# A change to a kernel

A Trainium2 kernel in raw Bass. Each change is traced through the code before it is run; then its result is given, and at the end why.

## The inputs

From the reference program:

~~~python
D_MODEL = 2048
BATCH = 1
SEQ = 256
DEPTH = 1
POOL_WIDTH = 1024
POOL_GROUPS = 4
POOL_WINDOWS = (2, 4, 8, 16)
POOL_GROUP_DIM = POOL_WIDTH // POOL_GROUPS
CONF_WIDTH = 1024
CONF_KERNEL = 31
SCONV_WIDTH = 1024
SCONV_KERNEL = 3
N_BRANCH = 3
OFF_POOL = POOL_WIDTH
OFF_CONF = OFF_POOL + 2 * CONF_WIDTH
OFF_SCONV = OFF_CONF + 3 * SCONV_WIDTH
D_IN = OFF_SCONV + N_BRANCH * D_MODEL
D_FF = 5504
FFN_KERNEL = 3
EPS = 1e-6
DEPTH_2 = 2
GRID_W = 64
CTX_LEN = 256
HD = 64
H_A = 8
D_A = H_A * HD
H_B = 12
HKV_B = 4
D_B = H_B * HD
KV_B = HKV_B * HD
H_C = 6
NOPE_C = 128
ROPE_DIM = 64
QK_C = NOPE_C + ROPE_DIM
V_C = 128
D_C = H_C * V_C
Q_LORA = 768
KV_LORA = 512
D_MIX = D_A + D_B + D_C
N_IN = 3 * D_A + D_B + 2 * KV_B + Q_LORA + KV_LORA + ROPE_DIM + D_MIX
NA_ROWS = 8
NA_COLS = 16
SW_WINDOW = 128
SW_BLOCK = 128
Q_BLOCK = 128
ROPE_BASE = 10000.0
ADA_SCALE = 0.5
NEG_INF = -1e30
_drawn_inputs = setup_inputs
def setup_inputs(seed=0):
    out = dict(first_inputs(seed))
    for name, value in second_inputs(seed + 1).items():
        if name != "x":
            out[name + "_2"] = value
    return out
def setup_inputs(seed=0):
    import zlib
    import numpy as np
    out = dict(_drawn_inputs(seed))
    spreads = {}
    factors = {'gate_b': 8.0,
     'pool_scale': 2.673,
     'conf_conv_b': 4.894,
     'conf_ln_g': 3.374,
     'conf_ln_b': 8.0,
     'ctx_2': 3.242,
     'norm_w_2': 8.0,
     'b_ada_2': 8.0,
     'qn_a_2': 8.0,
     'kn_a_2': 8.0,
     'rpb_a_2': 8.0,
     'qn_b_2': 8.0,
     'kn_b_2': 8.0,
     'sink_b_2': 8.0,
     'qa_norm_2': 8.0,
     'kva_norm_2': 8.0,
     'w_qb_2': 4.386,
     'qn_c_2': 8.0,
     'kn_c_2': 8.0}
    for name, (base, spread) in spreads.items():
        noise = np.random.default_rng([zlib.crc32(name.encode()), seed]).standard_normal(out[name].shape)
        drawn = base * np.exp(spread * noise) if base else spread * noise
        out[name] = __import__('jax').numpy.asarray(drawn.astype(out[name].dtype))
    for name, factor in factors.items():
        out[name] = (out[name] * factor).astype(out[name].dtype)
    return out
~~~

## The kernel

This version passes the check below. Parts that the changes do not touch are left out, as marked.

~~~python
from contextlib import ExitStack
import numpy as np
import concourse.bass as bass
from concourse import mybir
F32 = mybir.dt.float32
F32R = mybir.dt.float32r
ALU = mybir.AluOpType
ACT = mybir.ActivationFunctionType
AX_X = mybir.AxisListType.X
P = 128
D = 2048
S = 256
KD = D // P
EPS = 1e-6
SLOTS = 8
HI_SLOTS = 4
QW = 8 * P
BANKS = 4
# ... lines 19 to 21 left out
LATE = 3
# ... lines 23 to 25 left out
KB = BR // P
# ... lines 27 to 32 left out
FF_CH = D_FF // P
FF_GROUP = 8
FF_GROUPS = FF_CH // FF_GROUP
FF_REST = FF_CH - FF_GROUPS * FF_GROUP
# ... lines 37 to 46 left out
NA_ROWS, NA_COLS = 8, 16
# ... lines 48 to 53 left out
def weave(quarters, mods, before=0, lags=(0, 1, 2)):
    out, pos, cpos, a, n = [], 0, 0, 0, len(quarters)
    out = [dict(pre=[], mods=[], rows=[], fold=[], add=[]) for _ in range(n)]
    for t, (nq, m) in list(enumerate(zip(quarters, mods), 0)):
# ... lines 58 to 74 left out
    return out
FFN_WEAVE = [weave([2] * 2 * FF_GROUP + [1] * KD, m, lags=(0, 3, 4)) for m in MOD_GROUPS]
# ... lines 77 to 84 stand in the diff
ROWS0, _n = {}, 0
for _name, _m in ROW_MODS.items():
# ... lines 87 to 91 left out
OUT_WEAVE = weave([2] * KD, MOD_OUT)
# ... lines 93 to 118 left out
Q0, T0 = {}, {}
# ... lines 120 to 124 left out
def _banks():
    banks, free, last = [], [], {}
    for name, _, nt in PHASES:
        for t in range(nt):
            ts = len(banks)
# ... lines 130 to 136 left out
BANK, FREE = _banks()
# ... lines 138 to 144 left out
    for name, nq, _ in PHASES:
# ... lines 146 to 148 left out
        elif name in ("z0", "z1"):
            l = int(name[1])
            own = {pos for e in Z_WEAVE[l] for pos, _ in e["pre"] + e["mods"]}
        elif name in ROW_WEAVE or name in ("c1", "out0"):
# ... lines 153 to 186 left out
def repeat(eng, count, body, peel=0):
# ... lines 188 to 199 left out
def build(nc, stream, xT, ctxT, params, consts, natten, out):
    c_dram = nc.dram_tensor("c_dram", (2, P * KD), F32, kind="Internal").ap()
    resid = nc.dram_tensor("resid_dram", (P, KD * 2 * S), F32, kind="Internal").ap()
    KIB = 1024
    at = {}
    top = [(nc.sbuf_base + 31) // 32 * 32]
    def region(name, size):
        at[name] = top[0]
# ... lines 208 to 229 left out
    thirdcat = sb("thirdcat", [KB, 2 * S], F32R, "q")
    glu = sb("glu", [KB, S], F32, "q", 16 * KIB)
    conv = sb("conv", [KB, S], F32, "q", 24 * KIB)
    qkv = sb("qkv", [12, 2 * S], F32, "q")
# ... lines 234 to 270 left out
    sq = sb("sq", [4, 2 * S], F32, "work", 0)
# ... lines 272 to 274 left out
    tmp = sb("tmp", [2, 2 * S], F32, "work", 12 * KIB)
    arow = sb("arow", [2, 512], F32, "q", 34 * KIB)
    sig = sb("sig", [2, S], F32, "work", 0)
    half = sb("half", [4, S], F32, "work", 2 * KIB)
# ... lines 279 to 285 left out
    csq = sb("csq", [4, 2 * S], F32, "q", 12 * KIB)
# ... lines 287 to 293 left out
    with ExitStack() as ctx:
        psum = ctx.enter_context(nc.psum_tensor("psum", [P, 8, 512], F32))
        def sem(name):
            return ctx.enter_context(nc.semaphore(name))
        raw_in = [sem(f"raw_in{i}") for i in range(SLOTS)]
        hi_ready = sem("hi_ready")
        lo_ready = sem("lo_ready")
        weights_used = sem("weights_used")
        psum_free = sem("psum_free")
# ... lines 303 to 317 left out
        ctx_in = sem("ctx_in")
        vector_stage = sem("vector_stage")
# ... lines 320 to 325 stand in the diff
        cat_tmp = sem("cat_tmp")
        cat_hi = sem("cat_hi")
        cat_lo = sem("cat_lo")
        sig_ready = sem("sig_ready")
        sig_used = sem("sig_used")
# ... lines 331 to 335 left out
        piece_lo = sem("piece_lo")
# ... lines 337 to 385 left out
        norm2_rst = sem("norm2_rst")
        h2_tmp = sem("h2_tmp")
# ... lines 388 to 393 stand in the diff
        h_lo = sem("h_lo")
        ones = cv("ones")
        halves = cv("halves")
        jobs = []
        src_no = cat_no = pair_no = 0
        def job(name, srcs, n, width, scale=(), cat=(), after=None, roped=False, eps=EPS, at_=None, pairs=None):
# ... lines 400 to 406 left out
        def whole(ap):
            return (ap, ones, 0, P)
# ... lines 409 to 411 left out
        JOBS_OF = {}
# ... lines 413 to 416 left out
        def rst_of(j, p0=0, p1=P):
# ... lines 418 to 429 left out
        def running(name, acc, c, dst, pairs=None, eps=EPS):
# ... lines 431 to 436 left out
        group("final", lambda: running("final", racc[:, 1, S:2 * S], S, fin_rst[:, :]))
# ... lines 438 to 443 stand in the diff
                group("hc1", lambda: running("hc1", racc[:, 0, S:2 * S], S, fin_rst[:, :], (1, 1)))
            def heads(base, count, pname, width, roped):
                for k in range(count):
# ... lines 447 to 453 left out
                heads(0, 6, "qn_b", chunks_w(l), True)
                heads(6, 2, "kn_b", 2 * S, True)
# ... lines 456 to 462 stand in the diff
            group(f"ckv{l}", lambda: lora("ckv", 6, 4, "kva_norm", ckvcat, 0))
# ... lines 464 to 469 stand in the diff
                                  (f"kpe{l}", [cqk[:, KR, 0:S]]),
# ... lines 471 to 478 left out
        def projections(name, l):
            w = chunks_w(l)
            tiles_, items = [], {}
            def at_(u, *item):
                items.setdefault(u, []).append(item)
# ... lines 484 to 493 left out
            if name in "ab":
                nt = 12 if name == "a" else 10
                nq_, nv_ = (4, 4) if name == "a" else (6, 2)
                for t in range(nt):
                    at = ROW_WEAVE["a0"][t]["pos"] if name + str(l) == "a0" else 2 * t
# ... lines 499 to 502 left out
            else:
                for t in range(11):
                    tiles_.append((Q0[f"c{l}"] + (C1_WEAVE if l else ROW_WEAVE["c0"])[t]["pos"], 2, 8, hcat, 0, 2 * S if t < 5 else w, qkv, t + 6 if t < 5 else t - 5))
                for t in range(12):
                    tiles_.append((Q0[f"kvb{l}"] + t, 1, 4, ckvcat, 0, 2 * S, cqk if t < 6 else qkv, KN + t if t < 6 else t - 6))
                for t in range(9):
# ... lines 509 to 523 stand in the diff
                for m in range(7):
                    at_(k0 + 3 + m, "cat", cq, m)
# ... lines 526 to 536 left out
                for i in range(9):
                    at_(q0_ + i + 1, "csq", n0 + 7 + i)
                    at_(q0_ + i + 2, "col", n0 + 7 + i)
                    if i % 3 == 0:
# ... lines 541 to 547 stand in the diff
            return tiles_, [items.get(u, []) for u in range(steps)]
        CSQS = 16
        csqs = []
        for l in range(LAYERS):
# ... lines 552 to 556 left out
            for i in range(9):
                t, m = i // 3, i % 3
                if m == 0:
                    csqs.append(dict(l=l, src=psum[:, BANK[T0[f"qb{l}"] + i], 0:w_], sel=halves[:, 0::HD],
                                     col=40, width=w_, group=3 + t, tile=23 + i, psum=True))
# ... lines 562 to 568 left out
        Y_PLACE = KD - Y_EARLY
        tiles_of_c = [projections("c", l)[0] for l in range(LAYERS)]
        def copied(first, t):
            return first + t + 1 + BANKS
        pairs, PAIRS_OF = [], {}
        biases = []
        def pair_of(l, kind, c, qt):
            q0 = P * qt
            ctx_q = qt >= 2
            k0, nk = (S, S) if ctx_q else (0, 2 * S)
# ... lines 579 to 627 left out
        PIECE = {"pooled": 0, "sconv": 8, "acc": 16, "ffn": 32}
        XT = {"wo": 0, "ffn": KD, "out0": 2 * KD, "out1": 3 * KD + 1}
        RS = {"ln": 0, "wo": KB, "ctx": KB + KD, "ffn": KB + 2 * KD, "out0": KB + 3 * KD}
        SIG = {"conf": 0, "sconv": 8, "br_c": 16, "br_a": 32, "br_b": 48, "ffn": 64, "z0": 64 + FF_CH, "z1": 64 + FF_CH + KD}
# ... lines 632 to 639 left out
        def _(sp):
# ... lines 641 to 662 left out
            def load(n0, i):
                for k in range(SLOTS):
                    n = n0 + SLOTS * i + k
                    sp.wait_ge(weights_used, n + 1)
                    src = stream[n] if isinstance(n, int) else \
# ... lines 668 to 689 left out
        def _(act):
            def hi(c, d=0):
# ... lines 692 to 698 left out
                act.activation(whi[:, c % HI_SLOTS, 0:n], raw[:, slot, 0:n], ACT.Copy).then_inc(hi_ready, 1)
# ... lines 700 to 704 left out
            def squares(j, a, b):
                J = jobs[j]
                if J["name"] in SPLIT:
                    n, i = J["src0"], 2 * (split_no(j) % 2)
                    act.wait_ge(sq_used, n - (j > 0 and jobs[j - 1]["name"] in SPLIT))
                    act.activation(sq[:, i, 0:J["width"]], J["srcs"][0][0], ACT.Square)
                    act.drain()
                    act.activation(sq_hi[:, i + 1, 0:J["width"]], sq[:, i, 0:J["width"]], ACT.Copy).then_inc(sq_split, 1)
                    return
                for m in range(a, b):
                    ap, _, p0, p1 = J["srcs"][m]
                    n = J["src0"] + m
                    if n >= 4:
# ... lines 718 to 723 stand in the diff
                act.activation(r, r, ACT.Sqrt).then_inc(sqrt_ready, 1)
            def cat_hi_part(J, m):
                _, parts, cat, k = J["cat"][m]
# ... lines 727 to 734 left out
            def run_job(j):
                J = jobs[j]
# ... lines 737 to 745 left out
            def of_tile(func, dst, bank, s, d, no, nb, bias=0.0, width=S, scale=1.0, c0=0, done=sig_ready):
                act.wait_ge(weights_used, s + d + SLOTS + 1)
                act.wait_ge(sig_used, no + nb + 1)
                act.activation(dst[:, no % 2, 0:width], psum[:, bank, c0:c0 + width], func, bias=bias,
                               scale=scale).then_inc(done, 1)
# ... lines 751 to 786 left out
            def conf(i):
                for k in range(8):
# ... lines 789 to 794 left out
                    if k % 4 == 3:
# ... lines 796 to 798 left out
                        act.activation(sig[:, no % 2, :], half[:, 0, :], ACT.Sigmoid).then_inc(sig_ready, 1)
# ... lines 800 to 802 left out
            for k in range(16):
                hi(C0["pool"] + k + AHEAD)
                if k % 2 == 1:
                    t = k // 2
                    act.wait_ge(weights_used, Q0["pool"] + k + SLOTS + 1)
                    if t >= 2:
                        act.wait_ge(piece_ready, PIECE["pooled"] + t - 1)
                    act.activation(pool_input(t)[:, PADW:], psum[:, (T0["pool"] + t) % BANKS, 0:S],
                                   ACT.Copy).then_inc(pool_copied, 1)
                    act.drain().then_inc(psum_free, 1)
                    if t:
                        piece(PIECE["pooled"] + t - 1, 0, thirdcat, t - 1, 0)
            def sconv(i):
                for k in range(24):
                    s, d = Q0["sconv"] + k, 24 * i
                    hi(C0["sconv"] + k + AHEAD, d)
# ... lines 819 to 826 stand in the diff
            sconv(1)
            for k in range(2):
                hi(C0["mix"] + k + AHEAD)
                act.wait_ge(weights_used, Q0["mix"] + k + SLOTS + 1)
# ... lines 831 to 834 left out
            def branch(name, r):
                def body(i):
                    for k in range(24):
                        s, d = Q0[name] + k, 24 * i
                        hi(C0[name] + k + AHEAD, d)
                        if k % 3 == 1:
                            t = k // 3
                            of_tile(ACT.Identity, right, (T0[name] + 2 * t) % BANKS, s, d, SIG[name] + t, 8 * i,
                                    bias=pv("gate_b", 8 * i + (KD * r + t)), c0=S, done=right_ready)
                        if k % 3 == 2:
# ... lines 845 to 850 stand in the diff
                            piece(PIECE["acc"] + k // 3 - 1, 8 * i, hcat, 8 * i + k // 3 - 1, S)
                    if name == "br_b":
                        piece(PIECE["acc"] + 7, 8 * i, hcat, 8 * i + 7, S)
# ... lines 854 to 878 left out
            def y_hi(l, g):
# ... lines 880 to 883 left out
                at = (a + Y_PLACE) % KD
# ... lines 885 to 901 left out
            def ffn(weave_, c0, cb, n, g=0, at_=None, wide=None):
                for t, e in enumerate(weave_):
                    if wide is not None and 0 < t <= 2 * n:
                        ts = T0["ffn"] + 32 * wide + t - 1
# ... lines 906 to 936 left out
                act.wait_ge(x_tile, XT["ffn"] + k + 1)
# ... lines 938 to 946 left out
            def norm_extra(t):
                k = t - 2
                if 0 <= k < KD:
                    act.wait_ge(h2_tmp, k + 1)
                    act.activation(hcat[:, k, S:2 * S], h2_stage(k), ACT.Copy).then_inc(h2_hi, 1)
# ... lines 952 to 956 left out
            def projected(name, l):
                tiles_, items = projections(name, l)
                first = T0[f"{name}{l}"]
                for u, (s, nq) in enumerate(t[0:2] for t in tiles_):
# ... lines 961 to 965 left out
                    if nq == 2:
# ... lines 967 to 973 stand in the diff
                        n, C = it[1], csqs[it[1]]
                        if n == CSQS * l:
                            ckv = jobs[JOBS_OF[f"ckv{l}"][0]]
                            act.wait_ge(cat_lo, ckv["cat0"] + len(ckv["cat"]))
                        if C["psum"]:
                            act.wait_ge(weights_used, tiles_of_c[l][C["tile"]][0] + SLOTS + 1)
                        else:
                            act.wait_ge(psum_free, copied(first, C["tile"]))
                        if n >= 4:
                            act.wait_ge(csq_used, n - 3)
                        act.activation(csq[:, n % 4, 0:C["width"]], C["src"], ACT.Square).then_inc(csq_ready, 1)
                    elif it[0] in ("kfin", "qfin"):
                        col_root(l, it[1] + (3 if it[0] == "qfin" else 0))
                    elif it[0] == "vt":
                        n = it[1]
                        act.wait_ge(vt_ready, n + 1)
                        act.activation(vtok[:, :, vts[n][1]:vts[n][1] + P],
                                       psum[:, 7, :].rearrange("p (t c) -> p t c", t=4),
                                       ACT.Copy).then_inc(vt_used, 1)
                    elif it[0] == "cat" and it[2] < len(jobs[it[1]]["cat"]):
                        cat_hi_part(jobs[it[1]], it[2])
# ... lines 995 to 1000 stand in the diff
                minus, total, sink = column("minus", no), column("total", no), column("sink", no)
# ... lines 1002 to 1021 left out
            def gate(l, z):
                name, t = Z_TILE[l][z]
                of_tile(ACT.Tanh, tmp, BANK[T0[name] + t], SQ[C0[name] + 2 * t + 1], 0, SIG[f"z{l}"] + z, 0,
                        width=chunks_w(l), scale=0.5)
            def z_beside(kind, l, carry):
                name, us = f"z{kind}{l}", PAIRS_OF[f"{kind}{l}"]
                at = beside(kind, l)
# ... lines 1029 to 1094 left out
        def _(vec):
            def fence():
                vec.drain()
# ... lines 1098 to 1108 left out
            def tile_done(s, d):
                vec.wait_ge(weights_used, s + d + SLOTS + 1)
# ... lines 1111 to 1123 left out
            def deviation(j, between=None):
                J = jobs[j]
# ... lines 1126 to 1142 left out
            def cat_chunk(j, m):
                J = jobs[j]
# ... lines 1145 to 1243 left out
            def piece_low(n, cat, k, c0, loff):
                vec.wait_ge(piece_hi, n + 1)
                vec.tensor_tensor(cat[:, k, c0 + loff:c0 + loff + S], tmp[:, n % 2, 0:S], cat[:, k, c0:c0 + S].bitcast(F32),
                                  ALU.subtract).then_inc(piece_lo, 1)
# ... lines 1248 to 1250 left out
            for k in range(16):
                lo(C0["pool"] + k + AHEAD)
                if k % 2 == 1:
# ... lines 1254 to 1259 left out
                    shift, m, src = 1, 0, u
                    while shift < POOL_WINDOWS[t // 2]:
# ... lines 1262 to 1264 left out
                        shift, src = 2 * shift, upad[:, m, :]
                    vec.wait_ge(piece_lo, n + 1)
# ... lines 1267 to 1273 left out
            def sconv(i):
                for k in range(24):
                    s, d = Q0["sconv"] + k, 24 * i
                    lo(C0["sconv"] + k + AHEAD, d)
                    if i == 0 and k == 1:
                        piece_low(PIECE["pooled"] + KB - 1, thirdcat, KB - 1, 0, S)
                    c = k // 6
# ... lines 1281 to 1293 stand in the diff
                            fence()
                            axpy(half[:, 1, lag:S], half[:, 0, 0:S - lag], pv("sconv_w", w0 + 2 - lag))
# ... lines 1296 to 1305 stand in the diff
            vec.wait_ge(piece_lo, PIECE["sconv"] + KB - 1 + 2)
            piece_low(PIECE["sconv"] + KB - 1, hcat, KB - 1, S, 2 * S)
            for k in range(2):
                lo(C0["mix"] + k + AHEAD)
                for m in range(4):
                    t = 4 * k + m
                    vec.wait_ge(mixed_hi, t + 1)
                    vec.scalar_tensor_tensor(hcat[:, KB + t, 3 * S:4 * S], psum[:, BANK[T0["mix"] + t], 0:S],
                                             pv("pool_scale", t), hcat[:, KB + t, S:2 * S].bitcast(F32), ALU.mult,
                                             ALU.subtract).then_inc(psum_free, 1)
            vec.drain().then_inc(mixed_lo, 1)
            def branch(name):
                def body(i):
                    for k in range(24):
                        s, d = Q0[name] + k, 24 * i
                        lo(C0[name] + k + AHEAD, d)
                        if k % 3 == 1:
                            t = k // 3
                            vec.wait_ge(right_ready, SIG[name] - SIG["br_c"] + t + 8 * i + 1)
                            vec.tensor_tensor(right[:, t % 2, :], psum[:, (T0[name] + 2 * t) % BANKS, 0:S],
                                              right[:, t % 2, :], ALU.add).then_inc(psum_free, 1)
                            vec.drain().then_inc(logit_ready, 1)
                        if k % 3 == 2:
# ... lines 1329 to 1339 stand in the diff
                            elif name == "br_a":
                                vec.tensor_tensor(acc, acc, dst, ALU.add)
                            else:
                                n = PIECE["acc"] + t
                                vec.wait_ge(piece_lo, n + 8 * i + 1)
                                vec.tensor_tensor(tmp[:, n % 2, 0:S], acc, dst, ALU.add).then_inc(piece_ready, 1)
# ... lines 1346 to 1387 left out
            def y_lo(l, g):
                a, b = YCAT[g]
                w, at = chunks_w(l), (a + Y_PLACE) % KD
# ... lines 1391 to 1393 left out
            def mean_squares(l, g):
                n, bank = 6 * l + g, col_bank(g)
# ... lines 1396 to 1487 left out
                        vec.tensor_tensor(ada_t[:, c, j:j + 4], row_sum[:, c, :], pv("b_ada", j, 4), ALU.add)
            def ffn(weave_, c0, q0, t0, cb, block0, n, g=0, at_=None, wide=None):
# ... lines 1490 to 1495 stand in the diff
                    tile_done(s, 0)
                    if t < 2 * n:
                        c, v, cd = t // 2, t % 2, FF_GROUP * g
                        dst = half[:, 2 * v + c % 2, :]
                        w0 = ((cd + (cb + c)) * 2 + v) * FF_K
                        if wide is None:
                            vec.tensor_tensor(up[:, :], psum[:, (t0 + t) % BANKS, 0:S], rst_of(JOBS_OF["norm2"][0]),
                                              ALU.mult).then_inc(psum_free, 1)
                        else:
                            vec.wait_ge(up_right, 2 * FF_GROUP * (wide - 1) + t + 1)
                            vec.tensor_tensor(up[:, :], psum[:, (t0 + t) % BANKS, 0:S], tmp[:, t % 2, S:2 * S],
                                              ALU.add).then_inc(psum_free, 1)
# ... lines 1508 to 1843 left out
        def _(pe):
            def weight(c, col, n=P):
                return whi[:, c % HI_SLOTS, col:col + n], wlo[:, SQ[c] % SLOTS, col:col + n]
            def tile(s, d, ts, td, cat, c0, loff, width, nq=2, nch=8, k0=0, ready=None, beside_=None, rows=(), rows_made=None, made=0):
                pe.wait_ge(psum_free, FREE[ts] + td)
                dst = psum[:, BANK[ts], 0:width]
                for q in range(nq):
                    pe.wait_ge(lo_ready, s + q + d + 1)
                    if ready:
                        ready(q)
                    for k in range(nch):
                        kk = (k0 + 8 * q + k) % KD
                        h, l_ = weight(s + q, P * k)
                        pe.matmul(dst, h, cat[:, kk, c0:c0 + width], start=(q == 0 and k == 0), stop=False)
                        pe.matmul(dst, h, cat[:, kk, c0 + loff:c0 + loff + width], start=False, stop=False)
                        if rows and q == nq - 1 and k == nch - 1:
                            pe.wait_ge(rows_made, made + rows[-1][1] + 1)
                        last = pe.matmul(dst, l_, cat[:, kk, c0:c0 + width], start=False,
                                         stop=(q == nq - 1 and k == nch - 1))
                        if k == nch - 1:
                            last.then_inc(weights_used, 1 + (len(rows) if q == nq - 1 else 0))
                        if beside_ and k % 4 == 3:
                            beside_(2 * q + k // 4)
# ... lines 1867 to 1875 left out
            def wide_chunk(s, bank, c0, k, kk, first, last):
                h, l_ = weight(s, P * k)
                both = hcat[:, kk, :].rearrange("p (l t c) -> p t l c", l=2, t=2)[:, c0 // S, :, :]
                pe.matmul(psum[:, bank, :].rearrange("p (l c) -> p l c", l=2), h, both, start=first, stop=False)
                return pe.matmul(psum[:, bank, 0:S], l_, both[:, 0, :], start=False, stop=last)
            def tiles(name, count, step, cat, c0, loff, width, skip=0, k0=0, wide=False):
                def body(i, t0=0):
                    for t in range(t0, step):
                        if wide:
                            wide_tile(C0[name] + 2 * t, 2 * step * i, T0[name] + t, step * i, c0, k0=k0)
                            continue
                        tile(C0[name] + 2 * t, 2 * step * i, T0[name] + t, step * i, cat, c0, loff, width, k0=k0)
                if not skip:
                    repeat(pe, count // step, body)
                else:
                    body(0, skip)
                    with pe.Fori(1, count // step) as i:
                        body(i)
# ... lines 1894 to 1911 left out
            def first_two(name, ready):
                s, t, width = C0[name], T0[name], S
                pe.wait_ge(psum_free, FREE[t + 1])
                def one(tile_, kk):
                    h, l_ = weight(s + 2 * tile_ + kk // 8, P * (kk % 8))
# ... lines 1917 to 1937 left out
            def ctx_part(tile_, q):
# ... lines 1939 to 1941 left out
                for k in range(8):
                    kk = 8 * q + k
                    h, l_ = weight(s, P * k)
# ... lines 1945 to 1947 left out
            def sums(j, a, b):
                J = jobs[j]
# ... lines 1950 to 1955 left out
                if J["name"] in SPLIT:
                    i = 2 * (split_no(j) % 2)
                    pe.wait_ge(sq_ready, J["src0"] + 1)
                    pe.matmul(dst, halves_r[:, :], sq_hi[:, i + 1, 0:w], start=True, stop=False)
                    pe.matmul(dst, halves_r[:, :], sq_hi[:, i, 0:w], start=False, stop=True).then_inc(sq_used, 1)
                    return
                for m in range(a, b):
# ... lines 1963 to 1969 stand in the diff
                sums(j, 0, len(jobs[j]["srcs"]))
            def cat_ready(j):
                J = jobs[j]
                pe.wait_ge(cat_lo, J["cat0"] + len(J["cat"]))
            pe.sem_inc(weights_used, SLOTS)
            HC = (hcat, 0, 2 * S, S)
            pe.wait_ge(psum_free, 1)
            for kk in range(KD):
                if kk % 8 == 0:
                    pe.wait_ge(lo_ready, kk // 8 + 1)
                pe.wait_ge(xg_lo, kk + 1)
                h, l_ = weight(kk // 8, P * (kk % 8))
# ... lines 1982 to 1984 left out
                if kk % 8 == 7:
                    last.then_inc(weights_used, 1)
# ... lines 1987 to 1989 left out
            tiles("conf", 16, 4, hcat, S, 2 * S, S, skip=2)
            pe.wait_ge(consts_in, 32)
# ... lines 1992 to 1998 stand in the diff
                pe.wait_ge(lo_ready, s + 1)
                for m in range(4):
                    t = 4 * k + m
                    pe.wait_ge(psum_free, FREE[T0["mix"] + t])
                    dst = psum[:, BANK[T0["mix"] + t], 0:S]
                    for c in range(2):
                        h, l_ = weight(s, P * (2 * m + c))
                        src = thirdcat[:, 2 * (t // 2) + c, :]
                        pe.matmul(dst, h, src[:, 0:S], start=(c == 0), stop=False)
# ... lines 2008 to 2019 stand in the diff
                    body(i)
# ... lines 2021 to 2026 left out
            pe.wait_ge(piece_lo, PIECE["acc"] + 2)
            branch("br_c", hcat, S, 2 * S, 0)
            pe.wait_ge(mixed_lo, 1)
            branch("br_a", hcat, S, 2 * S, KB)
            pe.wait_ge(vector_stage, STAGE["third_cat"])
# ... lines 2032 to 2052 stand in the diff
                            if first and kk == 0:
                                pe.wait_ge(lo_ready, q0 + t + d + 1)
                            if halved:
                                last = down_chunk((t0 + t) % BANKS, q0 + t, kk, kk == 0, not first)
                                continue
                            h, l_ = weight(q0 + t, P * kk)
                            dst = psum[:, (t0 + t) % BANKS, 0:S]
                            pe.matmul(dst, h, thirdcat[:, kk, 0:S], start=(kk == 0), stop=False)
                            pe.matmul(dst, h, thirdcat[:, kk, S:2 * S], start=False, stop=False)
                            last = pe.matmul(dst, l_, thirdcat[:, kk, 0:S], start=False, stop=not first)
                        if not first:
                            last.then_inc(weights_used, 1)
            def ffn(weave_, c0, q0, t0, cb, block0, n, g=0, at_=None, first=None, wide=False, group=None):
                def ready(k):
# ... lines 2067 to 2072 stand in the diff
                        wide_tile(s, dc, t0 + t, td, S)
                    elif t < 2 * n:
# ... lines 2075 to 2082 stand in the diff
                            tile(s, dc, t0 + t, td, thirdcat, 0, S, S, nq=1, nch=n)
                    mod_fold(e, block0)
                    mod_quarters(e["mods"], q0, 0)
# ... lines 2086 to 2096 left out
            def projected(name, l):
                tiles_, items = projections(name, l)
                first = T0[f"{name}{l}"]
                for u, (s, nq, nch, cat, k0, w) in enumerate(t[0:6] for t in tiles_):
# ... lines 2101 to 2103 left out
                    ready = None
                    if name == "a" and l and u == 4:
                        ready = lambda q: pe.wait_ge(h_lo, jobs[JOBS_OF["hc1"][0]]["pair0"] + 4 * q + 4 + 2)
# ... lines 2107 to 2212 left out
            def token_sums(j):
                J = jobs[j]
# ... lines 2215 to 2328 left out
        def _(pool):
# ... lines 2330 to 2380 left out
            pool.drain().then_inc(sq_ready, 1)
# ... lines 2382 to 2389 left out
            pool.drain()
            repeat(pool, 4, wo)
# ... lines 2392 to 2398 stand in the diff
            pool.drain().then_inc(sq_ready, 1)
            def ffn_group(g):
                for c in range(FF_GROUP):
# ... lines 2402 to 2412 left out
            pool.wait_ge(weights_used, Q0["wo"] + 31 + SLOTS + 1)
# ... lines 2414 to 2424 left out
            pool.drain().then_inc(sq_ready, 2)
# ... lines 2426 to 2434 left out
            def crow0_load(half_):
                src = c_dram[:, QW * half_:QW * half_ + QW].unsqueeze(0).to_broadcast([P, 2, QW])
                pool.dma_start(crow0[:, :, :], src).then_inc(crow0_in, 16)
            def rope(l, n):
# ... lines 2439 to 2441 left out
                pool.tensor_tensor(t, t, cv("sin"), ALU.mult)
                pool.tensor_tensor(ropes[r], ropes[r], cv("cos"), ALU.mult)
# ... lines 2444 to 2449 stand in the diff
                pool.dma_start(r, X[:, :, 0:S]).then_inc(spilled, 16)
                if l == 0:
# ... lines 2452 to 2457 left out
                for n in range(len(JOBS_OF[f"b{l}"])):
                    rope(l, n)
# ... lines 2460 to 2465 stand in the diff
                    pool.dma_start(crow[:, :], c_dram[0].unsqueeze(0).to_broadcast([P, P * KD])).then_inc(crow_in, 16)
                for a, b, done in ((0, 8, 4), (8, KD, len(YCAT))):
# ... lines 2468 to 2471 left out
                if l == 0:
# ... lines 2473 to 2476 left out
                    pool.drain().then_inc(sq_ready, 1)
                    add_square(RS["out0"] + KD, KD % 2, 0, racc[:, 0, S:2 * S])
                    pool.drain().then_inc(sq_ready, 1)
# ... lines 2480 to 2522 left out
        qa, ka, va, qb, kb, vb, cq, ckv, kpe, z = np.split(
            u, [512, 1024, 1536, 2304, 2560, 2816, 3584, 4096, 4160], axis=1)
# ... lines 2525 to 2602 left out
    dc = np.clip(c[None] - c[:, None], -(NA_COLS - 1), NA_COLS - 1) + NA_COLS - 1
# ... lines 2604 to 2624 left out
~~~

## The check

Each version is built for the chip and then run in the instruction-level simulator with its race detector on. The run must end, and the outputs must be finite and agree with the reference within bounds. A version can fail by a data race, a semaphore race, a deadlock, NaN or inf, wrong values, a read of memory that it has not written, or a refusal by the build. The simulator fills memory that was never written with NaN and refuses most reads of bytes that still belong to an earlier tile.

## Change 1, to the kernel above

~~~diff
--- before.py
+++ after.py
@@ -77,8 +77,8 @@
 REST_WEAVE = weave([2] * 2 * FF_REST + [1] * KD, [0] * (2 * FF_REST + KD))
 Z_SPLIT = [(2, 6, 8), (4, 5, 7)]
 Z_BEFORE = 0
-Z_FRONT = [[], [4, 5, 6, 7]]
-Z_CONV = [[[4], [5, 6]], [[], [8], [9], [10]]]
+Z_FRONT = [[4], [4, 5, 6, 7]]
+Z_CONV = [[[], [5, 6]], [[], [8], [9], [10]]]
 A1_PAIRS = [(4,), (5, 6), (7,), (8,)]
 ROW_MODS = dict(a0=[0] * 10 + [1, 1], za0=[1] * 6, c0=[2, 2, 0, 2, 2, 2, 1, 1, 2, 1, 1])
 ROW_WEAVE = {name: weave([2] * len(m), m) for name, m in ROW_MODS.items()}
@@ -320,6 +320,8 @@
         sq_ready = sem("sq_ready")
         sq_used = sem("sq_used")
         sq_split = sem("sq_split")
+        part_ready = sem("part_ready")
+        part_used = sem("part_used")
         halves_in = sem("halves_in")
         stat_ready = sem("stat_ready")
         sqrt_ready = sem("sqrt_ready")
@@ -388,6 +390,10 @@
         h2_hi = sem("h2_hi")
         h2_lo = sem("h2_lo")
         up_right = sem("up_right")
+        sconv_right = sem("sconv_right")
+        sconv_added = sem("sconv_added")
+        branch_right = sem("branch_right")
+        branch_added = sem("branch_added")
         norm2_lo = sem("norm2_lo")
         scaled_ready = sem("scaled_ready")
         h_hi = sem("h_hi")
@@ -438,6 +444,9 @@
         def chunks_w(l):
             return 2 * S if l == 0 else S
         QROPE, KN, KR = 6, 9, 15
+        LORA_SUMS = {"ckv": (3,), "cq": (2, 3)}
+        LORA_ADDS = {"ckv": (0, 3), "cq": (3, 4)}
+        LORA_BASE = {"ckv": 6, "cq": 0}
         def layer_jobs(l):
             if l:
                 group("hx1", lambda: running("hx1", racc[:, 0, 0:S], 0, psum[:, 7, 0:S], (1, 0)))
@@ -456,7 +465,8 @@
             group(f"b{l}", gb)
             def lora(name, base, count, pname, cat, first):
                 w = chunks_w(l) if name == "cq" else 2 * S
-                srcs = [whole(qkv[:, base + k, 0:w]) for k in range(count)]
+                srcs = [whole(sq[:, n, 0:w]) for n in LORA_SUMS[name]] if l == 0 else \
+                    [whole(qkv[:, base + k, 0:w]) for k in range(count)]
                 pieces = [(qkv[:, base + k, 0:w], [(0, w, pv(pname, count * l + k), None)], cat, first + k)
                           for k in range(count)]
                 job(name, srcs, P * count, w, cat=pieces)
@@ -464,6 +474,8 @@
             group(f"cq{l}", lambda: lora("cq", 0, 6, "qa_norm", hcat, 10))
         for l in range(LAYERS):
             layer_jobs(l)
+        def added(j):
+            return j in (*JOBS_OF["ckv0"], *JOBS_OF["cq0"])
         ropes, ROPES_OF = [], {}
         for l in range(LAYERS):
             for name, targets in ((f"b{l}", [qkv[:, k, 0:S] for k in range(8)]),
@@ -509,15 +521,24 @@
                     tiles_.append((Q0[f"qb{l}"] + t, 1, 6, hcat, 10, w, cqk, QROPE + t // 3 if t % 3 == 0 else 2 * (t // 3) + t % 3 - 1))
                 k0, v0, q0_ = 11, 17, 23
                 ckv, cq = JOBS_OF[f"ckv{l}"][0], JOBS_OF[f"cq{l}"][0]
-                at_(4, "sq", ckv, 0, 4, 3)
-                at_(5, "sum", ckv, 0, 4)
+                if l == 0:
+                    for m in range(4):
+                        at_(m + 1, "part", ckv, m, m)
+                    at_(5, "sum", ckv, 0, 1)
+                    for m in range(6):
+                        at_(6 + m, "part", cq, m, 5 + m)
+                    at_(k0, "sum", cq, 0, 1)
+                    at_(k0 + 1, "sum", cq, 1, 2)
+                else:
+                    at_(4, "sq", ckv, 0, 4, 3)
+                    at_(5, "sum", ckv, 0, 4)
+                    at_(9, "sq", cq, 0, 3, 7)
+                    at_(10, "sum", cq, 0, 3)
+                    at_(k0, "sq", cq, 3, 6, 10)
+                    at_(k0 + 1, "sum", cq, 3, 6)
                 at_(5, "fin", ckv)
                 for m in range(5):
                     at_(6 + m, "cat", ckv, m)
-                at_(9, "sq", cq, 0, 3, 7)
-                at_(10, "sum", cq, 0, 3)
-                at_(k0, "sq", cq, 3, 6, 10)
-                at_(k0 + 1, "sum", cq, 3, 6)
                 at_(k0 + 1, "fin", cq)
                 at_(k0 + 1, "kpe")
                 at_(k0 + 1, "rope", ROPES_OF[f"kpe{l}"][0])
@@ -541,7 +562,7 @@
                         at_(q0_ + i + 1, "rope", ROPES_OF[f"qc{l}"][i // 3])
                     if i % 3 == 2:
                         at_(q0_ + i + 2, "qfin", i // 3)
-            order = ("sum", "kpe", "fin", "rope", "vt", "cat", "col", "kfin", "spread", "qfin", "sq", "csq", "sqlo")
+            order = ("sum", "kpe", "fin", "rope", "vt", "cat", "col", "kfin", "spread", "qfin", "sq", "part", "csq", "sqlo")
             for u in items:
                 items[u].sort(key=lambda it: order.index(it[0]))
             steps = max(len(tiles_), max(items) + 1)
@@ -718,6 +739,21 @@
                         after = J["src0"] if j and jobs[j - 1]["name"] in SPLIT else 0
                         act.wait_ge(sq_used, max(n - 3, after))
                     act.activation(sq[p0:p1, n % 4, 0:J["width"]], ap, ACT.Square).then_inc(sq_ready, 1)
+            def lora_square(j, m):
+                J = jobs[j]
+                a0, adds = LORA_ADDS[J["name"]]
+                src = qkv[:, LORA_BASE[J["name"]] + m, 0:J["width"]]
+                if m == 0:
+                    act.activation(J["srcs"][0][0], src, ACT.Square).then_inc(part_ready, 1)
+                elif m <= adds:
+                    a = a0 + m - 1
+                    if a >= 2:
+                        act.wait_ge(part_used, a - 1)
+                    act.activation(sq[:, a % 2, 0:J["width"]], src, ACT.Square).then_inc(part_ready, 1)
+                else:
+                    act.wait_ge(part_used, a0 + adds)
+                    act.wait_ge(sq_used, J["src0"] + 1)
+                    act.activation(J["srcs"][1][0], src, ACT.Square).then_inc(sq_ready, 1)
             def root(j):
                 act.wait_ge(stat_ready, j + 1)
                 r = hx1_factor if by_token(j) else rst_of(j)
@@ -819,8 +855,15 @@
                     if i == 0 and k == 0:
                         piece(PIECE["pooled"] + KB - 1, 0, thirdcat, KB - 1, 0)
                     c = k // 6
+                    bank = (T0["sconv"] + k // 2) % BANKS
                     if k % 6 == 1:
-                        of_tile(ACT.Copy, sig, (T0["sconv"] + k // 2) % BANKS, s, d, SIG["sconv"] + c, 4 * i)
+                        of_tile(ACT.Copy, sig, bank, s, d, SIG["sconv"] + c, 4 * i, c0=S)
+                    elif k % 2 == 1:
+                        n = 2 * (4 * i + c) + (k % 6 == 5)
+                        act.wait_ge(weights_used, s + d + SLOTS + 1)
+                        if n >= 2:
+                            act.wait_ge(sconv_added, n - 1)
+                        act.activation(tmp[:, n % 2, S:2 * S], psum[:, bank, S:2 * S], ACT.Copy).then_inc(sconv_right, 1)
                     if k % 6 == 5:
                         piece(PIECE["sconv"] + c, 4 * i, hcat, 4 * i + c, S)
             sconv(0)
@@ -845,6 +888,11 @@
                             t = k // 3
                             act.wait_ge(logit_ready, SIG[name] - SIG["br_c"] + t + 8 * i + 1)
                             act.activation(sig[:, t % 2, :], right[:, t % 2, :], ACT.Sigmoid).then_inc(sig_ready, 1)
+                            if name != "br_c":
+                                act.wait_ge(weights_used, s + d + SLOTS + 1)
+                                act.wait_ge(branch_added, SIG[name] - SIG["br_a"] + t + 8 * i)
+                                act.activation(tmp[:, 0, S:2 * S], psum[:, (T0[name] + 2 * t + 1) % BANKS, S:2 * S],
+                                               ACT.Copy).then_inc(branch_right, 1)
                         if k % 3 == 2 and name == "br_a":
                             ln_at(8 * i + k // 3)
                         if name == "br_b" and k and k % 3 == 0:
@@ -967,7 +1015,7 @@
                         hi(SQ.index(s) + 1 + AHEAD)
                 return items[len(tiles_):]
             def for_heads(todo, first, l):
-                for it in sorted(todo, key=lambda it: it[0] not in ("sq", "csq")):
+                for it in sorted(todo, key=lambda it: it[0] not in ("sq", "part", "csq")):
                     if it[0] == "fin":
                         root(it[1])
                     elif it[0] == "csq":
@@ -995,6 +1043,9 @@
                     elif it[0] == "sq":
                         act.wait_ge(psum_free, copied(first, it[4]))
                         squares(it[1], it[2], it[3])
+                    elif it[0] == "part":
+                        act.wait_ge(psum_free, copied(first, it[3]))
+                        lora_square(it[1], it[2])
             def probabilities(no):
                 u = pairs[no]
                 nk, nt, qt = u["nk"], u["nt"], u["q0"] // P
@@ -1281,13 +1332,20 @@
                     if k % 6 == 1:
                         taps(POOL_CONV, 16 * i + 4 * c, 4)
                     bank = (T0["sconv"] + k // 2) % BANKS
+                    if k % 6 == 1:
+                        no = SIG["sconv"] + c
+                        vec.wait_ge(sig_ready, no + 4 * i + 1)
+                        vec.tensor_tensor(half[:, 2, :], psum[:, bank, 0:S], sig[:, no % 2, :], ALU.add).then_inc(psum_free, 1)
+                        vec.drain().then_inc(sig_used, 1)
+                    elif k % 2 == 1:
+                        n = 2 * (4 * i + c) + (k % 6 == 5)
+                        vec.wait_ge(sconv_right, n + 1)
+                        vec.tensor_tensor(half[:, 3 * (n % 2), :], psum[:, bank, 0:S], tmp[:, n % 2, S:2 * S],
+                                          ALU.add).then_inc(psum_free, 1)
+                        vec.drain().then_inc(sconv_added, 1)
                     if k % 6 == 3:
-                        no = SIG["sconv"] + c
-                        tile_done(s, d)
-                        vec.wait_ge(sig_ready, no + 4 * i + 1)
-                        vec.tensor_tensor(half[:, 0, :], psum[:, bank, 0:S], sig[:, no % 2, :],
-                                          ALU.mult).then_inc(psum_free, 2)
-                        vec.drain().then_inc(sig_used, 1)
+                        vec.tensor_tensor(half[:, 0, :], half[:, 0, :], half[:, 2, :], ALU.mult)
+                        fence()
                         w0 = SCONV_K * (4 * i + c)
                         vec.tensor_scalar(half[:, 1, :], half[:, 0, :], pv("sconv_w", w0 + 2), None, ALU.mult)
                         for lag in (1, 2):
@@ -1296,10 +1354,8 @@
                         fence()
                     if k % 6 == 5:
                         n = PIECE["sconv"] + c
-                        tile_done(s, d)
                         vec.wait_ge(piece_lo, n + 4 * i + 1)
-                        vec.tensor_tensor(tmp[:, n % 2, 0:S], psum[:, bank, 0:S], half[:, 1, :],
-                                          ALU.mult).then_inc(psum_free, 1)
+                        vec.tensor_tensor(tmp[:, n % 2, 0:S], half[:, 3, :], half[:, 1, :], ALU.mult)
                         vec.drain().then_inc(piece_ready, 1)
             sconv(0)
             sconv(1)
@@ -1329,11 +1385,18 @@
                             t = k // 3
                             no = SIG[name] + t
                             acc = pick(X, 8 * i + t, S, 2 * S)
-                            tile_done(s, d)
-                            vec.wait_ge(sig_ready, no + 8 * i + 1)
+                            product = psum[:, (T0[name] + 2 * t + 1) % BANKS, 0:S]
                             dst = acc if name == "br_c" else half[:, t % 2, :]
-                            vec.tensor_tensor(dst, psum[:, (T0[name] + 2 * t + 1) % BANKS, 0:S], sig[:, no % 2, :],
-                                              ALU.mult).then_inc(psum_free, 1)
+                            if name == "br_c":
+                                tile_done(s, d)
+                                vec.wait_ge(sig_ready, no + 8 * i + 1)
+                                vec.tensor_tensor(dst, product, sig[:, no % 2, :], ALU.mult).then_inc(psum_free, 1)
+                            else:
+                                vec.wait_ge(branch_right, SIG[name] - SIG["br_a"] + t + 8 * i + 1)
+                                vec.tensor_tensor(dst, product, tmp[:, 0, S:2 * S], ALU.add).then_inc(psum_free, 1)
+                                vec.drain().then_inc(branch_added, 1)
+                                vec.wait_ge(sig_ready, no + 8 * i + 1)
+                                vec.tensor_tensor(dst, dst, sig[:, no % 2, :], ALU.mult)
                             vec.drain().then_inc(sig_used, 1)
                             if name == "br_c":
                                 taps(POOL_CONV + 1 + i, 4 * t, 4)
@@ -1490,6 +1553,8 @@
                 for t, e in enumerate(weave_):
                     for k in range(e["nq"]):
                         lo(c0 + e["cpos"] + k + AHEAD)
+                    if n < FF_GROUP and t == 2 * n:
+                        piece_low(PIECE["ffn"] + n - 1, thirdcat, n - 1, 0, S)
                     if at_:
                         at_(t)
                     s = q0 + e["pos"] + e["nq"] - 1
@@ -1963,7 +2028,7 @@
                     _, sel, p0, p1 = J["srcs"][m]
                     n = J["src0"] + m
                     pe.wait_ge(sq_ready, n + 1)
-                    src = J["srcs"][m][0] if J["at"] else sq[p0:p1, n % 4, 0:w]
+                    src = J["srcs"][m][0] if J["at"] or added(j) else sq[p0:p1, n % 4, 0:w]
                     pe.matmul(dst, sel[p0:p1], src, start=(m == 0),
                               stop=(m == len(J["srcs"]) - 1)).then_inc(sq_used, 1)
             def run_job(j):
@@ -1992,7 +2057,7 @@
             pe.wait_ge(halves_in, 1)
             pe.wait_ge(h1_lo, KD)
             tiles("pool", 8, 8, *HC)
-            tiles("sconv", 24, 12, *HC)
+            tiles("sconv", 24, 12, *HC, wide=True)
             pe.wait_ge(piece_lo, PIECE["sconv"] + 2)
             for k in range(2):
                 s = C0["mix"] + k
@@ -2008,12 +2073,28 @@
                         pe.matmul(dst, h, src[:, S:2 * S], start=False, stop=False)
                         last = pe.matmul(dst, l_, src[:, 0:S], start=False, stop=(c == 1))
                 last.then_inc(weights_used, 1)
+            def down_chunk(bank, s, kk, first, last):
+                h, l_ = weight(s, P * kk)
+                pe.matmul(psum[:, bank, :], h, thirdcat[:, kk, :], start=first, stop=False)
+                return pe.matmul(psum[:, bank, 0:S], l_, thirdcat[:, kk, 0:S], start=False, stop=last)
+            def branch_tile(s, ts, cat, c0, k0):
+                pe.wait_ge(psum_free, FREE[ts])
+                pe.wait_ge(lo_ready, s + 1)
+                for k in range(8):
+                    if cat is thirdcat:
+                        last = down_chunk(BANK[ts], s, k, k == 0, k == 7)
+                    else:
+                        last = wide_chunk(s, BANK[ts], c0, k, k0 + k, k == 0, k == 7)
+                last.then_inc(weights_used, 1)
             def branch(name, cat, c0, loff, k0):
                 def body(i):
                     for t in range(8):
                         s, ts = C0[name] + 24 * i + 3 * t, T0[name] + 16 * i + 2 * t
                         wide_tile(s, 0, ts, 0, 0)
-                        tile(s + 2, 0, ts + 1, 0, cat, c0, loff, S, nq=1, k0=k0)
+                        if name == "br_c":
+                            tile(s + 2, 0, ts + 1, 0, cat, c0, loff, S, nq=1, k0=k0)
+                        else:
+                            branch_tile(s + 2, ts + 1, cat, c0, k0)
                         if name == "br_a":
                             ln_at(8 * i + t)
                 for i in range(2):
@@ -2032,21 +2113,17 @@
             branch("br_b", thirdcat, 0, S, 0)
             wide_tile(C0["wo"], 0, T0["wo"], 0, S, ready=lambda q: pe.wait_ge(piece_lo, PIECE["acc"] + 8 * q + 8 + 2))
             tiles("wo", 16, 4, hcat, S, 2 * S, S, skip=1, wide=True)
-            def down_chunk(bank, s, kk, first, last):
-                h, l_ = weight(s, P * kk)
-                pe.matmul(psum[:, bank, :], h, thirdcat[:, kk, :], start=first, stop=False)
-                return pe.matmul(psum[:, bank, 0:S], l_, thirdcat[:, kk, 0:S], start=False, stop=last)
             def down_tile(s, d, ts, td, nch):
                 pe.wait_ge(psum_free, FREE[ts] + td)
                 pe.wait_ge(lo_ready, s + d + 1)
                 for kk in range(nch):
                     last = down_chunk(BANK[ts], s, kk, kk == 0, kk == nch - 1)
                 last.then_inc(weights_used, 1)
-            def late(q0, d, t0, td, nch, ready, halved):
+            def late(q0, d, t0, td, nch, ready, halved, count):
                 for first in (True, False):
                     if not first:
                         ready()
-                    for t in range(LATE):
+                    for t in range(count):
                         if first:
                             pe.wait_ge(psum_free, t0 + t + td + 1)
                         for kk in range(nch - 1) if first else (nch - 1,):
@@ -2067,6 +2144,7 @@
                     pe.wait_ge(piece_lo, FF_GROUP * g + (PIECE["ffn"] + cb + k + 2))
                 dc, td = FFN_C * g, 32 * g
                 halved = n == FF_GROUP and group != FF_GROUPS - 2
+                count = LATE if n == FF_GROUP else LATE + 1
                 for t, e in enumerate(weave_):
                     s = c0 + e["cpos"]
                     if t < 2 * n and wide:
@@ -2075,8 +2153,8 @@
                         tile(s, dc, t0 + t, td, *HC, ready=first if t == 0 else None)
                     elif t == 2 * n:
                         ready(n - 1)
-                        late(s, dc, t0 + t, td, n, lambda: ready(n), halved)
-                    elif t >= 2 * n + LATE:
+                        late(s, dc, t0 + t, td, n, lambda: ready(n), halved, count)
+                    elif t >= 2 * n + count:
                         if halved:
                             down_tile(s, dc, t0 + t, td, n)
                         else:
@@ -2392,7 +2470,7 @@
             pool.drain().then_inc(sq_ready, 1)
             pool.wait_ge(vector_stage, STAGE["silu_c"])
             pool.dma_start(c_dram.rearrange("c (p k) -> p c k", p=P), c_silu[:, :, :]).then_inc(c_stored, 16)
-            for c in range(FF_REST):
+            for c in range(FF_REST - 1):
                 piece(PIECE["ffn"] + c, 0, thirdcat, c, 0, S)
             for k in range(KD):
                 add_square(RS["ctx"] + k, k % 2, 0, racc[:, 0, S:2 * S])
@@ -2444,6 +2522,15 @@
                 pool.drain()
                 pool.tensor_tensor(ropes[r], ropes[r], t, ALU.add)
                 pool.drain().then_inc(rope_done, 1)
+            def lora_adds(name, j):
+                a0, adds = LORA_ADDS[name]
+                acc, w = jobs[j]["srcs"][0][0], jobs[j]["width"]
+                for m in range(1, adds + 1):
+                    a = a0 + m - 1
+                    pool.wait_ge(part_ready, (0 if name == "ckv" else 4) + m + 1)
+                    pool.tensor_tensor(acc, acc, sq[:, a % 2, 0:w], ALU.add)
+                    pool.drain().then_inc(part_used, 1)
+                pool.drain().then_inc(sq_ready, 1)
             for l in range(LAYERS):
                 r = resid.rearrange("p (k t) -> p k t", k=KD)[:, :, 0:S]
                 pool.wait_ge(vector_stage, STAGE["out0" if l else "x_ffn"])
@@ -2460,6 +2547,8 @@
                 if l == 0:
                     pool.wait_ge(gate0_mods, ROW_CHUNKS)
                     crow0_load(1)
+                    for name in ("ckv", "cq"):
+                        lora_adds(name, JOBS_OF[f"{name}0"][0])
                     pool.wait_ge(gate0_mods, 2 * ROW_CHUNKS)
                     pool.dma_start(crow_ctx[:, :], c_dram[1].unsqueeze(0).to_broadcast([P, P * KD])).then_inc(crow_in, 16)
                     pool.wait_ge(vt_used, VTS_OF["c0"][-1] + 1)
~~~

### Trace

1. Hunks in order.
- Z_FRONT/Z_CONV: entry 4 of layer 0 moves to the front.
- Semaphores part_*, sconv_*, branch_* are added.
- LORA tables: the ckv0 and cq0 jobs sum sq[3], and sq[2] with sq[3].
- Items: "part" replaces "sq" for l == 0.
- ACT `lora_square`; ACT sconv and branch copy the right PSUM half to tmp[..., S:2S].
- DVE sconv and branch add the halves; psum_free goes from 2+1 to 1+1+1.
- DVE ffn: a `piece_low` is added at t == 2n of the short group.
- PE: sums read `J["srcs"]`; sconv is wide; `branch_tile` is new; `late` takes a count (4 in the short group).
- Pool: one fewer FF_REST piece; `lora_adds` is added.

2. Does the lora count close? For ckv, m=0 writes sq[3] and m=1,2,3 give a=0,1,2 in sq[0],sq[1],sq[0]. For a=2 the wait is part_used >= 1, so a=0 is consumed. For cq, m=0 writes sq[2] and m=1..4 give a=3..6. a=3 waits part_used 2, and a=6 waits 5. m=5 waits part_used 7 and sq_used src0+1, then writes sq[3]. Pool waits part_ready m+1 for ckv and 4+m+1 for cq; cq m=1 waits 6, and ACT has made 4+2. In these jobs sq_ready has two incrementers, but Pool's follows ACT's part_ready, and ACT's last one follows sq_used, which follows Pool's. These are ordered.

3. Are the source rows there? Tiles 0..4 copy to qkv 6..10 and tiles 5..10 to qkv 0..5. Part ckv m waits copied(first, m), and cq m waits copied(first, 5+m). LORA_BASE 6 and 0 match. csq starts at 12 KiB of q, over qkv[6], but its first write waits for ckv's cat_lo, later on ACT than the squares. The first write of sq[3] has no sq_used wait of its own; b0's roots, which wait stat_ready, should cover it, though their placement is left out.

4. Can Pool be late? PE's ckv sum stands at unit 5, and Pool reaches `lora_adds` after gate0_mods ROW_CHUNKS. Row quarters total 2+6+16=24, and 12 falls at c0 unit 1 if ROW_CHUNKS counts them that way; its definition is left out. The next wait, 2*ROW_CHUNKS, would then end at unit 10. No cycle shows in the printed lines.

5. Wide sconv operands. HC gives c0=0, so `both` takes columns 0:256 and 512:768, the hi and lo parts at loff 2S. Columns 0:S of PSUM hold hi·hi plus lo·hi, and S:2S hold hi·lo. For c=0, k=1 gives half[2]=left+sig, k=3 (n=0) gives half[0]=left+tmp[0], then the multiply by half[2] and a fence; k=5 (n=1) gives half[3], then the multiply by half[1]. Each same-engine read follows a drain. On the last trip, i=1 c=3, n=14 and 15, with waits sconv_added 13 and 14. DVE starts on a bank only after ACT's copy of that same bank is signalled, so no two engines meet in one bank. The psum_free total stays at 3 per c.

6. Branch. br_a passes c0=S and k0=8: columns 256:512 and 768:1024, where the mixed pieces lie (`hcat[:, KB + t, 3 * S:4 * S]`). br_b uses thirdcat[:, kk, :], hi then lo, 512 columns, one bank. branch indices run 0..15 for br_a and 16..31 for br_b; ACT waits branch_added >= index, so tmp[:,0,S:2S] has been read before each rewrite. DVE dropped tile_done, yet branch_right follows ACT's weights_used wait. ACT's new wait for the third tile comes after its hi(), and PE's tile needs nothing later from ACT. Whether `ln_at` touches tmp is left out.

7. `late` with count 4: t runs 0..3, then `t >= 2 * n + count` takes the rest. The four tiles fill four banks, all opened before any closes. They wait psum_free t0+t+1, which concerns tiles four back, already evacuable. This holds.

8. The FFN piece. FF_CH=43, so FF_REST=3, with pieces 32, 33, 34. What does piece_lo read after piece n? Before the mix PE waits PIECE["sconv"]+2 = 10 for pieces 0..7, so piece n done means n+3. Hence `vec.wait_ge(piece_lo, n + 1)` proves only piece n-2, fitting tmp's two slots.

9. Now Pool lowers 32 and 33 (`range(FF_REST - 1)`) and DVE lowers 34 at t == 6: `piece_low(PIECE["ffn"] + n - 1, ...)`. Its only wait is piece_hi >= 35, and its tensor_tensor increments piece_lo. What orders this against Pool's increment for 33? Writing tmp slot 0 for 34 needs piece 32 lowered (35), by the two-slot pattern. Piece 33 sits in slot 1. ACT's hi of 34 follows piece_ready, and nothing printed makes it wait for Pool's low of 33. So Pool's 35→36 and DVE's increment are unordered.

10. Who waits? PE at t == 2n calls ready(n-1)=ready(2): piece_lo >= 32+2+2 = 36, meant to say 33 is lowered. With 32 done (35), DVE's increment for 34 can bring 36 while Pool has not written thirdcat[:,1,S:2S], which PE then reads in its kk=0,1 pass. ready(3) at 37 needs both and is sound. The other handoff from Pool to DVE, the end of sconv, stands behind `vec.wait_ge(piece_lo, PIECE["sconv"] + KB - 1 + 2)` = 17, piece 14 lowered. No such line stands at the new call. The matching value here would be 36.

11. Could a hidden line close it? The ffn lines that write tmp for piece 34 are left out; a wait stricter than n+1 there would order it. Whether piece 34's product is issued before t == 6 is also unseen; if not, this call would hang.

12. Weighing: lora, sconv and branch accounting close on the printed lines. The remaining fault is two engines incrementing piece_lo with no order, met by PE's wait for 36. Timing may usually favour Pool, but a race detector looks at ordering. The forecast is a semaphore race at piece_lo in the short FFN group.

Verdict before the run: it fails with a semaphore race (chance of passing: 24 in 100).

### Result

The version failed with a semaphore race.

~~~text
SemaphoreRace: DVE (I-8347) increments semaphore 150:piece_lo from 36 to 37 and is not ordered after PE (I-18288)'s wait for it >= 36, which can be met by Pool (I-33598) (incremented it to 36) and also by this update: on hardware the wait may pass after either.
~~~

## Trying a fix

Steps 9 and 10 found it: DVE's 36 to 37 on piece_lo is the new `piece_low` for piece 34, Pool's increment to 36 is piece 33, and PE's wait is `ready(2)`. The call needs the wait that sconv's counterpart has, before it increments.

~~~diff
--- before.py
+++ after.py
@@ -1555,4 +1555,5 @@
                         lo(c0 + e["cpos"] + k + AHEAD)
                     if n < FF_GROUP and t == 2 * n:
+                        vec.wait_ge(piece_lo, PIECE["ffn"] + n - 1 + 2)
                         piece_low(PIECE["ffn"] + n - 1, thirdcat, n - 1, 0, S)
                     if at_:
~~~

With n = 3 the new wait asks for 36, which only Pool's piece 33 can supply, so DVE's increment to 37 follows every increment that PE's wait counted. Piece 33 needs ACT's earlier hi part, and DVE already waits for ACT's later one, so a deadlock is unlikely. The main risk is another fault in the lora, sconv or branch changes, or in left-out users of `tmp` and `sq`, that this race hid. Chance of passing: 77 in 100.

The patched version passed the check.

The run confirms that the added wait removes the reported race and neither deadlocks nor uncovers another fault; the patched version was not run on a chip. The patch cures the fault. It gives up only the freedom of DVE to lower piece 34 before Pool has lowered piece 33. Making PE's `ready(n - 1)` in the short group wait for 37 would be another place, but `late` could then no longer start its first pass before the last piece is lowered. That variant was not run.

## Why change 1 failed

Where each increment adds 1, a wait for an intermediate count is sound only if each increment that it does not count is ordered after the wait or after the increments that it counts. The message applies this rule. In the passing kernel Pool lowered all three pieces in its own program.

By the code a chip is exposed too: PE can multiply `thirdcat[:, 1, S:2S]` before Pool has written it. Such wrong sums were not run.

The trace in hindsight. The forecast was right. Steps 9 and 10 decided it, and their counts hold on a recount, as does FF_REST = 43 - 40 = 3.

Step 11's two doubts are settled: no hidden line ordered the increments, and the call did not hang, since DVE reached 37. Step 3's "should cover it" for the first write of `sq[3]`, step 4's ROW_CHUNKS and step 6's `ln_at` rested on left-out lines. The patched version shares those lines and passed, so none of them trips the check; it was not tried on a chip.

To carry over. When some of the increments to one counting semaphore move to another engine, look at each wait for an intermediate count. Where each increment adds 1, every increment that such a wait does not count must be ordered after the wait or after the increments that it counts; a wait of the new incrementer for the old one's count is one way. A wait on the step's own input semaphore need not supply that order, and here `piece_hi` did not.
